# A change to a kernel

A Trainium2 kernel in Tile. Each change is traced through the code before it is run; then its result is given, and at the end why.

## The inputs

From the reference program:

~~~python
D_MODEL = 1024
BATCH = 1
SEQ = 2048
DEPTH = 1
N_MIXERS = 2
NORM_EPS = 1e-6
GLA_HEADS = 4
GLA_DK = D_MODEL // 2
GLA_DV = D_MODEL
GLA_DK_HEAD = GLA_DK // GLA_HEADS
GLA_DV_HEAD = GLA_DV // GLA_HEADS
GLA_RANK = 16
GLA_TAU = 16.0
GLA_CHUNK = 64
GLA_IN = 2 * GLA_DK + GLA_DV + GLA_RANK + GLA_DV
DSW_HEADS = 16
DSW_HEAD_DIM = D_MODEL // DSW_HEADS
DSW_WIDTH = DSW_HEADS * DSW_HEAD_DIM
DSW_GROUPS = ((128, 1), (512, 4), (2048, 16))
N_GROUPS = len(DSW_GROUPS)
DSW_IN = N_GROUPS * 3 * DSW_WIDTH + DSW_WIDTH
REL_BUCKETS = 32
REL_MAX_DIST = 2048
D_MIX = D_MODEL
M_HEADS = 4
M_DH = 96
M_W = M_HEADS * M_DH
M_CHUNK = 64
M_CONV = 4
A_HEADS = 6
A_KV = 2
A_DH = 64
A_W = A_HEADS * A_DH
A_KVW = A_KV * A_DH
WINDOW = 128
S_HEADS = 4
S_DH = 64
S_W = S_HEADS * S_DH
S_BLOCK = 128
EPS = 1e-6
SPLITS = (M_W, M_W, M_HEADS, M_HEADS, M_W,
          A_W, A_KVW, A_KVW, A_W,
          S_W, S_W, S_W, S_W)
N_IN = int(sum(SPLITS))
_drawn_inputs = setup_inputs
def setup_inputs(seed=0):
    out = dict(first_inputs(seed))
    for name, value in second_inputs(seed + 1).items():
        if name != "x":
            out[name + "_2"] = value
    return out
def setup_inputs(seed=0):
    import zlib
    import numpy as np
    out = dict(_drawn_inputs(seed))
    spreads = {}
    factors = {'g_post_2': 4.102,
     'm_conv_b_2': 6.072,
     'm_b_i_2': 64.0,
     'm_b_f_2': 24.224,
     'm_norm_g_2': 5.266,
     'm_skip_2': 8.0,
     'a_sinks_2': 25.303}
    for name, (base, spread) in spreads.items():
        noise = np.random.default_rng([zlib.crc32(name.encode()), seed]).standard_normal(out[name].shape)
        drawn = base * np.exp(spread * noise) if base else spread * noise
        out[name] = __import__('jax').numpy.asarray(drawn.astype(out[name].dtype))
    for name, factor in factors.items():
        out[name] = (out[name] * factor).astype(out[name].dtype)
    return out
~~~

## The kernel

This version passes the check below. Parts that the changes do not touch are left out, as marked.

~~~python
from contextlib import ExitStack
import numpy as np
import concourse.bass as bass
import concourse.tile as tile
from concourse import mybir
F32 = mybir.dt.float32
F32R = mybir.dt.float32r
BF16 = mybir.dt.bfloat16
U8 = mybir.dt.uint8
AF = mybir.ActivationFunctionType
OP = mybir.AluOpType
AX = mybir.AxisListType
PSUM = bass.MemoryType.PSUM
DRAM = bass.MemoryType.DRAM
S = 2048
D = 1024
T = 256
# ... lines 18 to 23 stand in the diff
        nc = self.nc
        P = self.pool
        self.cp = P("cp", 1)
        self.sp = P("stage", 2)
# ... lines 28 to 30 left out
        self.hT = [dram(f"hT{t}", [128, NK, T]) for t in range(NT)]
        self.oT = [dram(f"oT{t}", [128, NK, T]) for t in range(NT)]
        self.h2T = [dram(f"h2T{t}", [128, NK, T]) for t in range(NT)]
        self.yT = [dram(f"yT{t}", [128, NK, T]) for t in range(NT)]
# ... lines 35 to 37 left out
        self.rows = dram("rows", [2, 4, S])
# ... lines 39 to 42 left out
        self.ident = cp.tile([128, 128], F32, name="ident")
        nc.vector.tensor_scalar(self.ident, io, 0.0, None, op0=OP.is_equal)
# ... lines 45 to 51 left out
    def pool(self, name, bufs, space=None):
        kw = {} if space is None else dict(space=space)
        if space is not DRAM:
            kw["reuse_waits"] = "tile"
        return self.ctx.enter_context(self.tc.tile_pool(name=name, bufs=bufs, **kw))
    def scratch(self, ctx, name, bufs):
        return ctx.enter_context(self.tc.tile_pool(name=name, bufs=bufs, side="right", reuse_waits="tile"))
    def phase(self, ctx, name, halves=4, hf=1, pool_lo=(), **banks):
        tp = lambda n, **kw: ctx.enter_context(self.tc.tile_pool(name=n, reuse_waits="tile", **kw))
        self.banks = banks
        self.pp = tp("ps_" + name, bufs=1, space=PSUM)
        self.wp = tp("w_" + name, bufs=1)
        self.hp = tp("h_" + name, bufs=halves)
        self.hf, self.pool_lo = hf, pool_lo
        return tp("sb_" + name, bufs=2)
# ... lines 67 to 74 left out
    def act(self, out, src, func, **kw):
        i = self.nc.scalar.activation(out, src, func, **kw).ins
        self.behind(i, self.tab)
        self.acts.append(i)
    def ps(self, tag, shape):
        return self.pp.tile(shape, F32, name=tag, tag=tag, bufs=self.banks[tag])
    def split(self, hi, lo, src, eng=None):
        nc = self.nc
        nc.gpsimd.tensor_scalar(hi, src, 1.0, 0.0, op0=OP.mult, op1=OP.add)
        (eng or nc.vector).tensor_tensor(lo, src, hi.bitcast(F32), op=OP.subtract)
    def weights(self, src, name, n=256):
        nc = self.nc
        hi = self.wp.tile([128, NK, n], F32R, name=name + "h")
        lo = self.wp.tile([128, NK, n], F32R, name=name + "l")
        for j in range(0, NK, 2):
            st = self.sp.tile([128, 2, n], F32, name="stage", tag="stage")
# ... lines 91 to 96 stand in the diff
        return self.split_h(h)
    def split_h(self, h):
        nc = self.nc
        his, los = [], []
        for j in range(0, NK, 4):
            hi = self.hp.tile([128, 4, T], F32R, name="hh", tag="hh")
            lo = self.hp.tile([128, 4, T], F32R, name="hl", tag="hl")
            self.split(hi, lo, h[:, j:j + 4, :], nc.gpsimd if j in self.pool_lo else None)
# ... lines 105 to 108 left out
        mm = self.nc.tensor.matmul
# ... lines 110 to 114 left out
    def rstd(self, out, ss, n):
        nc = self.nc
        self.act(out, ss, AF.Ln, bias=self.epsc, scale=1.0 / n)
        self.act(out, out, AF.Exp, scale=-0.5)
    def silu_col(self, src, n, name):
        nc = self.nc
        e = self.cp.tile([128, n], F32, name=name)
        self.act(e, src, AF.Exp, scale=-1.0)
        self.act(e, e, AF.Ln, bias=self.onec)
        self.act(e, e, AF.Exp, scale=-1.0)
        nc.vector.tensor_tensor(e, src, e, op=OP.mult)
        return e
    def matvec(self, pool, w, c, col0, n, bufs=2):
        nc = self.nc
        acc = pool.tile([128, n], F32, name="mvacc", tag="mvacc", bufs=1)
        for k in range(NK):
            wt = pool.tile([128, n], F32, name="mvw", tag="mvw", bufs=bufs)
            nc.sync.dma_start(wt, w[k * 128:(k + 1) * 128, col0:col0 + n])
            for j in range(0, n, 512):
                if k == 0:
                    nc.vector.tensor_scalar(acc[:, j:j + 512], wt[:, j:j + 512], c[:, 0:1], None, op0=OP.mult)
                else:
                    nc.vector.scalar_tensor_tensor(acc[:, j:j + 512], wt[:, j:j + 512], c[:, k:k + 1],
                                                   acc[:, j:j + 512], op0=OP.mult, op1=OP.add)
        return acc
    def mod_cols(self, pool, w, c, bias, g, name):
        nc, cp = self.nc, self.cp
        G = cp.tile([128, NK], F32, name=name + "G")
        B = cp.tile([128, NK], F32, name=name + "B")
        pt = self.ps("tr", [128, 2 * NK])
        for half in range(2):
            acc = self.matvec(pool, w, c, half * D, D, 6)
            for j in range(NK):
                nc.tensor.matmul(pt[:, half * NK + j:half * NK + j + 1], acc[:, j * 128:(j + 1) * 128], self.onec,
                                 start=True, stop=True)
        nc.vector.tensor_tensor(B, pt[:, 0:NK], bias[:, 0:NK], op=OP.add)
        nc.vector.scalar_tensor_tensor(G, pt[:, NK:2 * NK], 1.0, bias[:, NK:2 * NK], op0=OP.add, op1=OP.add)
# ... lines 152 to 154 left out
        nc, cp, I = self.nc, self.cp, self.I
# ... lines 156 to 160 left out
    def make_h(self, h, xs, G, B):
        nc = self.nc
        for k in range(0, NK, 2):
            pt = self.ps("mm", [128, 2, T])
# ... lines 165 to 168 left out
            for kk in range(2):
                if kk == 0:
                    nc.scalar.activation(h[:, k + kk, :], pt[:, kk, :], AF.Identity,
                                         bias=B[:, k + kk:k + kk + 1], scale=G[:, k + kk:k + kk + 1])
# ... lines 173 to 176 left out
    def x_tile(self, wk, i):
# ... lines 178 to 180 left out
        sq = wk.tile([128, D], BF16, name="xsq", tag="xsq", bufs=1)
        ss = wk.tile([128, 1], F32, name="xss", tag="xss", bufs=2)
        nc.scalar.activation(sq, x, AF.Square, accum_out=ss)
# ... lines 184 to 203 left out
    def gla_pass(self, p, first):
        nc, tc, I = self.nc, self.tc, self.I
        with ExitStack() as ctx:
# ... lines 207 to 209 left out
            wq = self.weights(gw[p, 0], "wq")
            wk_ = self.weights(gw[p, 1], "wk")
# ... lines 212 to 215 left out
            for t in range(NT):
                if first:
                    h = self.hp.tile([128, NK, T], F32, name="hf", tag="hf", bufs=self.hf)
                    self.make_h(h, [self.x_tile(wk, t * 2 + i) for i in range(2)], self.G1, self.B1)
                    nc.sync.dma_start(self.hT[t], h)
                    hs = self.split_h(h)
                else:
                    hs = self.load_h(self.hT[t])
# ... lines 224 to 226 left out
    def late_mod(self, wk, j):
        nc, I = self.nc, self.I
        w, c, col = (I["ada_w"], self.ca, 2 * D + j * 512) if j < 2 else (I["mod2_w"], self.ca2, (j - 2) * 512)
        acc = self.matvec(wk, w, c, col, 512)
        if 2 <= j < 6:
            pt = self.ps("tr", [128, 4])
# ... lines 233 to 237 left out
            else:
                G = self.G2[:, i0:i0 + 4]
# ... lines 240 to 242 left out
        pt = self.ps("tr", [1, 512])
        nc.tensor.matmul(pt, self.onec, acc, start=True, stop=True)
        row = wk.tile([1, 512], F32, name="row", tag="row", bufs=1)
        src, dst = (I["gate_b1"], self.gate1) if j < 2 else (I["gate_b2"], self.gate2)
        cs = slice((j % 2) * 512, (j % 2) * 512 + 512)
        nc.sync.dma_start(row, src[0:1, cs])
        nc.vector.tensor_tensor(row, pt, row, op=OP.add)
# ... lines 250 to 254 left out
    def gla_tile(self, wk, p, t, hs, wq, wk_, wv0, wv1, wr0, wr1, ST):
        nc = self.nc
        mm = nc.tensor.matmul
# ... lines 258 to 265 left out
            pv = self.ps("mm", [128, 272])
# ... lines 267 to 269 left out
        pg = self.ps("tr", [16, T])
# ... lines 271 to 273 left out
        pa = self.ps("mm", [128, 2, T])
# ... lines 275 to 280 left out
        self.act(laf, laf, AF.Exp, scale=-1.0)
        self.act(laf, laf, AF.Ln, bias=self.onec)
# ... lines 283 to 289 left out
        self.act(E1, bm, AF.Exp, scale=1.0 / 16)
        self.act(bm, bm, AF.Exp, scale=-1.0 / 16)
# ... lines 292 to 296 left out
        self.act(dlf, dlf, AF.Exp, scale=-1.0 / 16)
        sc = 128.0 ** -0.5
        pq = self.ps("mm", [128, 2, T])
# ... lines 300 to 309 left out
        pk = self.ps("mm", [128, 2, T])
# ... lines 311 to 324 left out
            pv = self.ps("mm", [128, 256])
# ... lines 326 to 329 left out
            pr = self.ps("mm", [128, 2, 256])
# ... lines 331 to 342 left out
        pT = self.ps("tr", [128, 4, 128])
        for a in range(4):
            nc.tensor.transpose(pT[:, a, :], kS[:, a, :, :], self.ident)
        kT = wk.tile([128, 4, 128], F32, name="kT", tag="kT", bufs=1)
        nc.scalar.activation(kT, pT, AF.Copy)
        oT = wk.tile([128, 4, T], F32, name="oT", tag="oT", bufs=1)
        for i in range(2):
            po = self.ps("po", [128, 2, 256])
# ... lines 351 to 366 left out
            ss = wk.tile([128, 2], F32, name="ss", tag="ss")
# ... lines 368 to 375 left out
            pO = self.ps("tr", [128, 2, 2, 128])
# ... lines 377 to 384 left out
    def block1(self):
        nc, tc, I = self.nc, self.tc, self.I
# ... lines 387 to 391 left out
        with ExitStack() as ctx:
            self.banks = dict(tr=1)
            self.pp = ctx.enter_context(self.tc.tile_pool(name="ps_mv", bufs=1, space=PSUM, reuse_waits="tile"))
# ... lines 395 to 407 left out
    def out1_pass(self):
        nc, I = self.nc, self.I
        with ExitStack() as ctx:
            wk = self.phase(ctx, "out1", mm=4, tr=2)
            W = [self.weights(I["w_out1"][j], f"wo{j}") for j in range(4)]
# ... lines 413 to 417 left out
            for t in range(NT):
                hs = self.load_h(self.oT[t])
                xs = []
                for i in range(2):
# ... lines 422 to 425 left out
                    for half in range(2):
                        py = self.ps("mm", [128, 512])
                        for j in range(2):
                            self.dense3(py[:, j * 256:(j + 1) * 256], hs, slice(i * 128, i * 128 + 128),
                                        W[2 * half + j], slice(0, 256))
                        cs = slice(half * 512, half * 512 + 512)
                        nc.vector.tensor_tensor(xr[:, cs], py, gate[:, cs], op=OP.mult)
                        nc.gpsimd.tensor_tensor(xr[:, cs], xr[:, cs], x[:, cs], op=OP.add)
                    st = wk.tile([128, 4], F32, name="st", tag="st")
                    sq = wk.tile([128, D], BF16, name="sq", tag="sq", bufs=1)
                    nc.scalar.activation(sq, xr, AF.Square, accum_out=st[:, 0:1])
                    self.rstd(st[:, 1:2], st[:, 0:1], D)
                    nc.vector.scalar_tensor_tensor(x, xr, st[:, 1:2], fg, op0=OP.mult, op1=OP.mult)
                    nc.sync.dma_start(self.x1[r0:r0 + 128, :], x)
                    nc.scalar.activation(sq, x, AF.Square, accum_out=st[:, 2:3])
                    self.rstd(st[:, 3:4], st[:, 2:3], D)
                    xn = wk.tile([128, D], F32, name="xn", tag="xn", bufs=4)
                    nc.vector.tensor_scalar(xn, x, st[:, 3:4], None, op0=OP.mult)
                    xs.append(xn)
                if prev is not None:
                    self.put_h2(wk, t - 1, prev)
                prev = xs
            self.put_h2(wk, NT - 1, prev)
    def put_h2(self, wk, t, xs):
        h = wk.tile([128, NK, T], F32, name="h2", tag="h2", bufs=1)
        self.make_h(h, xs, self.G2, self.B2)
        self.nc.sync.dma_start(self.h2T[t], h)
    def fm(self, out, W, c0, hs):
        self.dense3(out, W, slice(c0, c0 + 128), hs, slice(0, T))
    def stack_k(self, ka, kb, pk, cols):
        nc = self.nc
        nc.scalar.activation(ka[0:64, cols], pk[0:64, :], AF.Copy)
        nc.scalar.activation(kb[64:128, cols], pk[64:128, :], AF.Copy)
        nc.vector.tensor_tensor(ka[64:128, cols], pk[0:64, :], ka[0:64, cols].bitcast(F32), op=OP.subtract)
        nc.vector.tensor_tensor(kb[0:64, cols], pk[64:128, :], kb[64:128, cols].bitcast(F32), op=OP.subtract)
    def stack_q(self, qs, pq):
        nc = self.nc
        for h in range(2):
            own, other = slice(h * 64, h * 64 + 64), slice(64 - h * 64, 128 - h * 64)
            nc.scalar.activation(qs[own, h, :], pq[own, :], AF.Copy)
            nc.scalar.activation(qs[other, h, :], pq[own, :], AF.Copy)
            nc.vector.tensor_tensor(qs[own, 2 + h, :], pq[own, :], qs[own, h, :].bitcast(F32), op=OP.subtract)
            nc.gpsimd.memset(qs[other, 2 + h, :].bitcast(F32), 0.0)
    def qk(self, out, qs, h, qt, ks):
        mm = self.nc.tensor.matmul
        mm(out, qs[:, h, qt], ks, start=True, stop=False)
        mm(out, qs[:, 2 + h, qt], ks, start=False, stop=True)
    def stick_pass(self):
        nc, I = self.nc, self.I
        mm = nc.tensor.matmul
        with ExitStack() as ctx:
            wk = self.phase(ctx, "stick", halves=3, mm=2, z=2, aT=2, po0=1, po1=1)
            self.table("sigmoid_and_others")
            wk_ = self.weights(I["c_w"][1], "sk")
            wq = self.weights(I["c_w"][0], "sq")
            wv = self.weights(I["c_wx"], "sv", 264)
            wz = self.weights(I["c_w"][2], "sz")
            kst = [wk.tile([128, S], F32R, name=f"kst{h}", tag=f"kst{h}", bufs=1) for h in range(4)]
            v = wk.tile([128, S // 128, 256], F32, name="sv", tag="sv", bufs=1)
# ... lines 485 to 518 stand in the diff
        po = self.ps(f"po{b}", [128, 128])
        carry = [None, None]
        end = (n + 1) * 128
        first = True
        while end > 0:
            w = min(512, end)
            s0 = end - w
            nb = w // 128
            aTs = []
            for h in range(2):
                pz = self.ps("z", [128, w])
                ks = kst[2 * b + h][:, s0:end]
                self.qk(pz, q, h, slice(i * 128, i * 128 + 128), ks)
                be = wk.tile([128, 512], F32, name="be", tag="be", bufs=4)
                ke = wk.tile([128, 516], F32, name="ke", tag="ke", bufs=4)
                self.act(ke[:, 0:w], pz, AF.Sigmoid, scale=-0.125)
                self.act(be[:, 0:w], pz, AF.Sigmoid, scale=0.125)
                if first:
                    for tl, fill in ((ke, 1.0), (be, 0.0)):
# ... lines 538 to 540 left out
                    nc.gpsimd.memset(ke[:, w:w + 1], 1.0)
                else:
                    nc.gpsimd.tensor_scalar(ke[:, w:w + 1], carry[h], 1.0, 0.0, op0=OP.mult, op1=OP.add)
                nc.vector.tensor_tensor_scan(ke[:, 0:w][:, ::-1], ke[:, 0:w][:, ::-1], zero.to_broadcast([128, w]),
                                             ke[:, w:w + 1], op0=OP.mult, op1=OP.add)
# ... lines 546 to 552 stand in the diff
                aT = wk.tile([128, 4, 128], F32, name="aT", tag="aT", bufs=3)
                if h == 0:
                    nc.scalar.activation(aT[:, 0:nb, :], pa[:, 0:nb, :], AF.Copy)
                else:
                    nc.vector.tensor_copy(aT[:, 0:nb, :], pa[:, 0:nb, :])
                aTs.append(aT)
            for j in range(nb):
                for h in range(2):
                    c = (2 * b + h) * 64
                    mm(po[h * 64:h * 64 + 64, :], v[:, s0 // 128 + j, c:c + 64], aTs[h][:, j, :],
# ... lines 563 to 569 stand in the diff
        self.act(tmp, tmp, AF.Ln, bias=self.onec)
        self.act(tmp, tmp, AF.Exp, scale=-1.0)
        nc.vector.tensor_tensor(out, src, tmp, op=OP.mult)
# ... lines 573 to 579 stand in the diff
            self.bcast(sink, I["sinks"][0:1, :])
            rel = wk.tile([128, 256], F32, name="rel", tag="rel", bufs=1)
            nc.gpsimd.iota(rel, pattern=[[-1, 256]], base=128, channel_multiplier=1,
                           allow_small_or_imprecise_dtypes=True)
            bias = wk.tile([128, 3, 2, 256], F32, name="bias", tag="bias", bufs=1)
            for g in range(3):
                for kv in range(2):
                    bt = bias[:, g, kv, :]
                    nc.vector.tensor_scalar(bt, rel, -float(np.float32(2.0 ** (-8.0 * (kv * 3 + g + 1) / 6))), None,
                                            op0=OP.mult)
                    nc.gpsimd.affine_select(bt, bt, pattern=[[-1, 256]], compare_op=OP.is_ge, fill=-1e30, base=128,
# ... lines 591 to 638 stand in the diff
        lo = 128 if n == 0 else 0
        nb = 1 if n == 0 else 2
        mx = wk.tile([128, 6], F32, name="mx", tag="mx")
        den = wk.tile([128, 6], F32, name="den", tag="den")
        es = wk.tile([128, 6], F32, name="es", tag="es")
        ss = []
        for g in range(3):
            p = self.ps("sc", [128, 2, 256])
            for kv in range(2):
                ks = kst[kv][:, i * 128 + lo:i * 128 + 256]
                self.qk(p[:, kv, lo:], qs[g], kv, slice(i * 128, i * 128 + 128), ks)
            s = wk.tile([128, 2, 256], F32, name="s", tag="s", bufs=6)
            nc.vector.scalar_tensor_tensor(s[:, :, lo:], p[:, :, lo:], 0.125, bias[:, g, :, lo:],
# ... lines 652 to 657 stand in the diff
        for g in range(3):
            for kv in range(2):
                j = 2 * g + kv
                self.act(ss[g][:, kv, lo:], ss[g][:, kv, lo:], AF.Exp, bias=mx[:, j:j + 1],
                                     accum_out=den[:, j:j + 1])
        self.act(es, es, AF.Exp)
        nc.vector.tensor_tensor(den, den, es, op=OP.add)
        nc.vector.reciprocal(den, den)
# ... lines 666 to 671 stand in the diff
            for kv in range(2):
                pt = self.ps("pT", [128, 3, 128])
                for g in range(3):
                    nc.tensor.transpose(pt[:, g, :], ss[g][:, kv, sb * 128:(sb + 1) * 128], self.ident)
                pT = wk.tile([128, 3, 128], F32, name="pT", tag="pT", bufs=4)
                if kv == 0:
                    nc.scalar.activation(pT, pt, AF.Copy)
# ... lines 679 to 689 stand in the diff
        one = lambda n, s: wk.tile(s, F32, name=n, tag=n, bufs=1)
        bif = one("bif", [128, 8])
        self.bcast(bif, I["m_bif"][0:1, :])
        g = one("gate8", [128, NC, 8])
        nc.vector.tensor_tensor(g, self.gsm, bif[:, None, :].to_broadcast([128, NC, 8]), op=OP.add)
        x, e = g[:, :, 4:8], one("ge", [128, NC, 4])
        nc.scalar.activation(e, x, AF.Abs)
        self.act(e, e, AF.Exp, scale=-1.0)
        self.act(e, e, AF.Ln, bias=self.onec)
        nc.vector.scalar_tensor_tensor(x, x, 0.0, e, op0=OP.min, op1=OP.subtract)
        rm = one("rmask", [4, 4, 128])
        nc.gpsimd.memset(rm, 1.0)
        nc.gpsimd.memset(rm[:, :, 0:1], 0.0)
        mp = one("mprev", [4, NC + 1])
        nc.vector.memset(mp[:, 0:1], 0.0)
        self.mst = self.cp.tile([128, NC, 3, 4], F32, name="mst")
        self.mtmp = g, rm, mp
    def mlstm_stats(self, wk, c0):
        nc = self.nc
# ... lines 709 to 744 stand in the diff
        with ExitStack() as ctx:
            wk = self.phase(ctx, "mlstm", mm=2, qk=1, st=1, nu=1, tr=2, kv=1)
            W = [self.weights(I["e_w"][j], f"mw{j}") for j in range(4)]
            W.append(self.weights(I["e_wh"], "mw4", 128))
            one = lambda n, s: wk.tile(s, F32, name=n, tag=n, bufs=1)
            def const(key, shape):
                t = one("c_" + key, shape)
                nc.sync.dma_start(t, I[key])
                return t
# ... lines 754 to 790 stand in the diff
                    for j in range(3):
                        nc.tensor.transpose(pt[:, j, :], vf[:, j, i * 128:(i + 1) * 128], self.ident)
                    v = wk.tile([128, 4, 98], F32, name="v", tag="v", bufs=3)
                    nc.gpsimd.memset(v[:, :, 96:97], 1.0)
                    nc.vector.tensor_copy(v[:, :, 0:96], pt.rearrange("p j c -> p (j c)").rearrange(
                        "p (h e) -> p h e", h=4))
                    vs.append(v)
                qT = wk.tile([96, 4, T], F32, name="qT", tag="qT")
                kT = wk.tile([96, 4, T], F32, name="kT", tag="kT")
                for w, dst, scale in ((wk_, kT, 1.0), (wq, qT, 96.0 ** -0.5)):
                    for hp in range(2):
                        p = self.ps("qk", [96, 2, T])
                        for hh in range(2):
                            blocks = MBLK[2 * hp + hh]
                            for n, (idx, blk) in enumerate(blocks):
                                mm(p[:, hh, :], w[:, idx, :], cu[:, blk, :], start=n == 0, stop=n == len(blocks) - 1)
                        if hp == 0:
# ... lines 808 to 828 stand in the diff
        nc.gpsimd.affine_select(w, w, pattern=[[0, 4], [1, 128]], compare_op=OP.is_ge, fill=0.0, base=0,
                                channel_multiplier=-1)
        ps = self.ps("st", [128, 4, 128])
# ... lines 832 to 845 stand in the diff
                nc.tensor.transpose(pt[:, h, :], kT[:, h, tok], self.ident[0:96, 0:96])
            kw = wk.tile([128, 4, 96], F32, name="kw", tag="kw", bufs=1)
            nc.vector.tensor_tensor(kw, pt, mst[:, c, 1, :, None].to_broadcast([128, 4, 96]), op=OP.mult)
            pk = self.ps("kv", [96, 4, 97])
# ... lines 850 to 875 stand in the diff
            nc.tensor.transpose(pt[:, j, :], hf[:, j * 128:(j + 1) * 128], self.ident)
        for j in range(3):
            yj = y[:, j, tok]
# ... lines 879 to 885 stand in the diff
            wk = self.phase(ctx, "out2", mm=6)
            W = [self.weights(I["w_out2"][j], f"wp{j}") for j in range(4)]
            gg = wk.tile([128, D], F32, name="gg2", tag="gg2", bufs=1)
            self.bcast(gg, self.gate2[0:1, :])
            for t in range(NT):
                hs = self.load_h(self.yT[t])
                for i in range(2):
# ... lines 893 to 895 left out
                    st = wk.tile([128, 4], F32, name="st", tag="st")
                    sq = wk.tile([128, D], BF16, name="sq", tag="sq", bufs=1)
                    pys = []
                    for half in range(2):
                        py = self.ps("mm", [128, 512])
                        for j in range(2):
                            self.dense3(py[:, j * 256:(j + 1) * 256], hs, slice(i * 128, i * 128 + 128),
                                        W[2 * half + j], slice(0, 256))
                        nc.scalar.activation(sq[:, half * 512:half * 512 + 512], py, AF.Square,
                                             accum_out=st[:, half:half + 1])
                        pys.append(py)
                    nc.vector.tensor_tensor(st[:, 2:3], st[:, 0:1], st[:, 1:2], op=OP.add)
                    self.rstd(st[:, 3:4], st[:, 2:3], D)
                    y = wk.tile([128, D], F32, name="y", tag="y", bufs=3)
                    for half in range(2):
                        cs = slice(half * 512, half * 512 + 512)
                        nc.vector.scalar_tensor_tensor(y[:, cs], pys[half], st[:, 3:4], gg[:, cs],
                                                       op0=OP.mult, op1=OP.mult)
                        nc.gpsimd.tensor_tensor(y[:, cs], y[:, cs], x[:, cs], op=OP.add)
# ... lines 915 to 922 left out
def prep(inp):
    f = lambda a: np.ascontiguousarray(np.asarray(a))
    col = lambda a: f(np.asarray(a).reshape(-1, 128).T)
    W = {}
# ... lines 927 to 935 left out
    for p in range(2):
        h0, h1 = 2 * p, 2 * p + 1
        gw.append([units(r(h0 * 128, 256)), units(r(512 + h0 * 128, 256)),
# ... lines 939 to 969 left out
        W[key] = col(inp[name][0])
# ... lines 971 to 977 left out
        W[key] = pad
# ... lines 979 to 986 left out
def kernel(**inputs):
# ... lines 988 to 990 left out
    W = prep(inputs)
    I, arrays = {}, {}
    for key, a in W.items():
        arrays[f"in_{key}"] = a
        I[key] = nc.dram_tensor(f"in_{key}", a.shape, mybir.dt.from_np(a.dtype), kind="ExternalInput").ap()
# ... lines 996 to 1000 left out
~~~

## The check

Each version is built for the chip and then run in the instruction-level simulator with its race detector on. The run must end, and the outputs must be finite and agree with the reference within bounds. A version can fail by a data race, a semaphore race, a deadlock, NaN or inf, wrong values, a read of memory that it has not written, or a refusal by the build. The simulator fills memory that was never written with NaN and refuses most reads of bytes that still belong to an earlier tile. Tile gives a tile its slot at its first write; tiles of one tag take their slots in the order in which the code first writes them, while other ready work may be reordered; a deadlock over slots is found when the kernel is built.

## Change 1, to the kernel above

~~~diff
--- before.py
+++ after.py
@@ -18,6 +18,17 @@
 NT = S // T
 NK = D // 128
 EPS = 1e-6
+def interleave(a, na, b, nb):
+    ia = ib = 0
+    while a is not None or b is not None:
+        if b is None or (a is not None and ia * nb <= ib * na):
+            if next(a, StopIteration) is StopIteration:
+                a = None
+            ia += 1
+        else:
+            if next(b, StopIteration) is StopIteration:
+                b = None
+            ib += 1
 class K:
     def __init__(self, tc, I, O, ctx):
         self.tc, self.nc, self.I, self.O, self.ctx = tc, tc.nc, I, O, ctx
@@ -91,6 +102,19 @@
             nc.sync.dma_start(st, src[:, j:j + 2, :])
             self.split(hi[:, j:j + 2, :], lo[:, j:j + 2, :], st)
         return [hi[:, k, :] for k in range(NK)], [lo[:, k, :] for k in range(NK)]
+    def pipeline(self, src, dense, nd, mix, nm):
+        hs = self.load_h(src[0])
+        def both(t):
+            nonlocal hs
+            h = hs
+            for n, _ in enumerate(dense(t, h)):
+                if n == 1 and t + 1 < NT:
+                    hs = self.load_h(src[t + 1])
+                yield
+        for _ in both(0):
+            pass
+        for t in range(NT):
+            interleave(mix(t), nm(t), both(t + 1) if t + 1 < NT else None, nd)
     def load_h(self, src):
         h = self.hp.tile([128, NK, T], F32, name="hf", tag="hf", bufs=self.hf)
         self.nc.sync.dma_start(h, src)
@@ -485,34 +509,46 @@
             self.nmul = 0
             zero = self.cp.tile([128, 1], F32, name="zero")
             nc.vector.memset(zero, 0.0)
-            for t in range(NT):
-                hs = self.load_h(self.h2T[t])
-                qs, sz = [], wk.tile([128, 2, T], F32, name="sz", tag="sz")
+            st = {}
+            def dense(t, hs):
+                p = self.ps("mm", [128, 2, T])
                 for b in range(2):
-                    p = self.ps("mm", [128, T])
-                    self.fm(p, wk_, b * 128, hs)
-                    self.stack_k(kst[2 * b], kst[2 * b + 1], p, slice(t * T, t * T + T))
+                    self.fm(p[:, b, :], wk_, b * 128, hs)
+                    yield
                 for b in range(2):
-                    p = self.ps("mm", [128, T])
-                    self.fm(p, wq, b * 128, hs)
+                    self.stack_k(kst[2 * b], kst[2 * b + 1], p[:, b, :], slice(t * T, t * T + T))
+                p = self.ps("mm", [128, 2, T])
+                for b in range(2):
+                    self.fm(p[:, b, :], wq, b * 128, hs)
+                    yield
+                qs = []
+                for b in range(2):
                     q = wk.tile([128, 4, T], F32R, name=f"q{b}", tag=f"q{b}")
-                    self.stack_q(q, p)
+                    self.stack_q(q, p[:, b, :])
                     qs.append(q)
                 for i in range(2):
                     p = self.ps("mm", [128, 264])
                     self.dense3(p, hs, slice(i * 128, i * 128 + 128), wv, slice(0, 264))
                     nc.scalar.activation(v[:, 2 * t + i, :], p[:, 0:256], AF.Copy)
                     nc.vector.tensor_copy(self.gsm[:, 2 * t + i, :], p[:, 256:264])
+                    yield
                 pz = self.ps("mm", [128, 2, T])
                 for b in range(2):
                     self.fm(pz[:, b, :], wz, b * 128, hs)
+                    yield
+                sz = wk.tile([128, 2, T], F32, name="sz", tag="sz")
                 self.act(sz, pz, AF.Sigmoid)
                 nc.vector.tensor_tensor(sz, pz, sz, op=OP.mult)
+                st[t] = qs, sz
+            def mix(t):
+                qs, sz = st.pop(t)
                 y = wk.tile([128, 2, T], F32, name="ys", tag="ys", bufs=1)
                 for i in range(2):
-                    for b in range(2):
-                        self.stick_rows(wk, 2 * t + i, b, qs[b], i, kst, v, zero, y, sz)
+                    rows = [self.stick_rows(wk, 2 * t + i, b, qs[b], i, kst, v, zero, y, sz) for b in range(2)]
+                    for _ in zip(*rows):
+                        yield
                 nc.sync.dma_start(self.yT[t][:, 6:8, :], y)
+            self.pipeline(self.h2T, dense, 8, mix, lambda t: sum((2 * t + i) // 4 + 1 for i in range(2)))
     def stick_rows(self, wk, n, b, q, i, kst, v, zero, y, sz):
         nc = self.nc
         mm = nc.tensor.matmul
@@ -546,7 +582,9 @@
                 eng = nc.gpsimd if self.nmul % 4 == 3 else nc.vector
                 self.nmul += 1
                 eng.tensor_tensor(be[:, 0:w], be[:, 0:w], ke[:, 1:w + 1], op=OP.mult)
-                carry[h] = ke[:, 0:1]
+                if s0:
+                    carry[h] = wk.tile([128, 1], F32, name="carry", tag="carry", bufs=8)
+                    nc.gpsimd.tensor_scalar(carry[h], ke[:, 0:1], 1.0, 0.0, op0=OP.mult, op1=OP.add)
                 pa = self.ps("aT", [128, 4, 128])
                 for j in range(nb):
                     nc.tensor.transpose(pa[:, j, :], be[:, j * 128:(j + 1) * 128], self.ident)
@@ -563,7 +601,10 @@
                        start=first and j == 0, stop=s0 == 0 and j == nb - 1)
             first = False
             end = s0
-        nc.vector.tensor_tensor(y[:, b, i * 128:i * 128 + 128], po, sz[:, b, i * 128:i * 128 + 128], op=OP.mult)
+            if end == 0:
+                sl = slice(i * 128, i * 128 + 128)
+                nc.vector.tensor_tensor(y[:, b, sl], po, sz[:, b, sl], op=OP.mult)
+            yield
     def silu_exp(self, out, src, tmp):
         nc = self.nc
         self.act(tmp, src, AF.Exp, scale=-1.0)
@@ -573,7 +614,7 @@
     def swa_pass(self):
         nc, I = self.nc, self.I
         with ExitStack() as ctx:
-            wk = self.phase(ctx, "swa", pool_lo=(4,), mm=2, sc=2, pT=2, po=1, tr=1)
+            wk = self.phase(ctx, "swa", pool_lo=(4,), mm=3, sc=2, pT=2, po=1)
             self.table("natural_log_exp_and_others")
             W = [self.weights(I["d_w"][j], f"aw{j}") for j in range(4)]
             sink = wk.tile([128, 6], F32, name="sink", tag="sink", bufs=1)
@@ -591,48 +632,60 @@
                                             channel_multiplier=1)
                     nc.gpsimd.affine_select(bt, bt, pattern=[[1, 256]], compare_op=OP.is_gt, fill=-1e30, base=0,
                                             channel_multiplier=-1)
-            kold, v = None, {}
-            for t in range(NT):
-                hs = self.load_h(self.h2T[t])
-                p = self.ps("mm", [128, T])
-                self.fm(p, W[1], 128, hs)
-                kst = [wk.tile([128, T + 128], F32R, name=f"akst{h}", tag=f"akst{h}") for h in range(2)]
-                self.stack_k(kst[0], kst[1], p, slice(128, T + 128))
+            kst, v, st = {}, {}, {}
+            def dense(t, hs):
+                p = self.ps("mm", [128, 2, T])
+                self.fm(p[:, 0, :], W[1], 128, hs)
+                yield
+                self.fm(p[:, 1, :], W[2], 0, hs)
+                yield
+                kst[t] = [wk.tile([128, T + 128], F32R, name=f"akst{h}", tag=f"akst{h}") for h in range(2)]
+                self.stack_k(kst[t][0], kst[t][1], p[:, 0, :], slice(128, T + 128))
                 if t:
                     for h in range(2):
-                        nc.gpsimd.tensor_scalar(kst[h][:, 0:128], kold[h][:, T:T + 128].bitcast(F32), 1.0, 0.0,
-                                                op0=OP.mult, op1=OP.add)
-                kold = kst
-                p = self.ps("mm", [128, T])
-                self.fm(p, W[2], 0, hs)
+                        nc.gpsimd.tensor_scalar(kst[t][h][:, 0:128], kst[t - 1][h][:, T:T + 128].bitcast(F32),
+                                                1.0, 0.0, op0=OP.mult, op1=OP.add)
                 vf = wk.tile([128, T], F32, name="vf", tag="vf", bufs=1)
-                nc.scalar.activation(vf, p, AF.Copy)
-                pt = self.ps("tr", [128, 2, 128])
+                nc.scalar.activation(vf, p[:, 1, :], AF.Copy)
+                qs, sz = [], wk.tile([128, 3, T], F32, name="az", tag="az")
+                p = self.ps("mm", [128, 2, T])
+                for g in range(2):
+                    self.fm(p[:, g, :], W[0], g * 128, hs)
+                    yield
+                for g in range(2):
+                    qs.append(wk.tile([128, 4, T], F32R, name=f"q{g}", tag=f"q{g}"))
+                    self.stack_q(qs[g], p[:, g, :])
+                pt = self.ps("pT", [128, 2, 128])
                 for i in range(2):
                     nc.tensor.transpose(pt[:, i, :], vf[:, i * 128:(i + 1) * 128], self.ident)
                 for i in range(2):
                     v[2 * t + i] = wk.tile([128, 128], F32, name="av", tag="av", bufs=5)
                     nc.vector.tensor_copy(v[2 * t + i], pt[:, i, :])
-                qs = []
-                for g in range(3):
-                    p = self.ps("mm", [128, T])
-                    self.fm(p, W[g // 2], (g % 2) * 128, hs)
-                    q = wk.tile([128, 4, T], F32R, name=f"q{g}", tag=f"q{g}")
-                    self.stack_q(q, p)
-                    qs.append(q)
-                sz = wk.tile([128, 3, T], F32, name="az", tag="az")
-                for g in range(3):
-                    p = self.ps("mm", [128, T])
-                    self.fm(p, W[2 + (g + 1) // 2], ((g + 1) % 2) * 128, hs)
-                    self.silu_exp(sz[:, g, :], p, sz[:, g, :])
+                p = self.ps("mm", [128, 2, T])
+                self.fm(p[:, 0, :], W[1], 0, hs)
+                yield
+                self.fm(p[:, 1, :], W[2], 128, hs)
+                yield
+                qs.append(wk.tile([128, 4, T], F32R, name="q2", tag="q2"))
+                self.stack_q(qs[2], p[:, 0, :])
+                self.silu_exp(sz[:, 0, :], p[:, 1, :], sz[:, 0, :])
+                p = self.ps("mm", [128, 2, T])
+                for g in range(2):
+                    self.fm(p[:, g, :], W[3], g * 128, hs)
+                    yield
+                self.silu_exp(sz[:, 1:3, :], p, sz[:, 1:3, :])
+                st[t] = qs, sz
+            def mix(t):
+                qs, sz = st.pop(t)
                 y = wk.tile([128, 3, T], F32, name="ya", tag="ya", bufs=1)
-                for i in range(2):
-                    self.swa_rows(wk, 2 * t + i, i, qs, kst, v, bias, sink, y, sz)
-                nc.sync.dma_start(self.yT[t][:, 3:6, :], y)
                 if t == 0:
                     self.mlstm_gates(wk)
+                for i in range(2):
+                    yield from self.swa_rows(wk, 2 * t + i, i, qs, kst[t], v, bias, sink, y, sz)
+                nc.sync.dma_start(self.yT[t][:, 3:6, :], y)
                 if 2 <= t < 6:
-                    self.mlstm_stats(wk, (t - 2) * 4)
+                    yield from self.mlstm_stats(wk, (t - 2) * 4)
+            self.pipeline(self.h2T, dense, 8, mix, lambda t: 18 + 4 * (2 <= t < 6))
     def swa_rows(self, wk, n, i, qs, kst, v, bias, sink, y, sz):
         nc = self.nc
         mm = nc.tensor.matmul
@@ -652,6 +705,7 @@
                                            op0=OP.mult, op1=OP.add)
             nc.vector.tensor_reduce(mx[:, 2 * g:2 * g + 2], s[:, :, lo:], axis=AX.X, op=OP.max)
             ss.append(s)
+            yield
         nc.vector.tensor_tensor(mx, mx, sink, op=OP.max)
         nc.vector.tensor_scalar(mx, mx, -1.0, None, op0=OP.mult)
         nc.vector.tensor_tensor(es, sink, mx, op=OP.add)
@@ -666,6 +720,7 @@
         for g in range(3):
             nc.gpsimd.tensor_tensor(ss[g][:, :, lo:], ss[g][:, :, lo:],
                                     den[:, 2 * g:2 * g + 2, None].to_broadcast([128, 2, 256 - lo]), op=OP.mult)
+        yield
         po = self.ps("po", [128, 3, 128])
         pTs = {}
         for sb in range(2 - nb, 2):
@@ -679,11 +734,13 @@
                 else:
                     nc.vector.tensor_copy(pT, pt)
                 pTs[sb, kv] = pT
+                yield
         for sb in range(2 - nb, 2):
             for kv in range(2):
                 mm(po[kv * 64:kv * 64 + 64, :, :], v[n - 1 + sb][:, kv * 64:kv * 64 + 64], pTs[sb, kv],
                    start=sb == 2 - nb, stop=sb == 1)
         nc.vector.tensor_tensor(y[:, :, i * 128:i * 128 + 128], po, sz[:, :, i * 128:i * 128 + 128], op=OP.mult)
+        yield
     def mlstm_gates(self, wk):
         nc, I = self.nc, self.I
         NC = S // 128
@@ -709,36 +766,38 @@
         one = lambda n, s: wk.tile(s, F32, name=n, tag=n, bufs=1)
         g, rm, mp = self.mtmp
         flat = lambda a: a.rearrange("p c t -> p (c t)")
-        if True:
-            li, b, m = one("liR", [4, 4, 128]), one("lfR", [4, 4, 128]), one("mR", [4, 4, 128])
-            for half, dst in ((0, li), (4, b)):
-                pt = self.ps("tr", [4, 4, 128])
-                for j in range(4):
-                    nc.tensor.transpose(pt[:, j, :], g[:, c0 + j, half:half + 4], self.ident)
-                nc.vector.tensor_copy(dst, pt)
-            nc.vector.tensor_tensor_scan(flat(m), flat(b), flat(li), mp[:, c0:c0 + 1], op0=OP.add, op1=OP.max)
-            nc.vector.tensor_copy(mp[:, c0 + 1:c0 + 5], m[:, :, 127])
-            nc.vector.tensor_tensor_scan(flat(b), flat(rm), flat(b), 0.0, op0=OP.mult, op1=OP.add)
-            pt = self.ps("tr", [128, 4, 3, 4])
-            def columns(j, src):
-                for c in range(4):
-                    nc.tensor.transpose(pt[:, c, j, :], src[:, c, :], self.ident[0:4, 0:4])
-            nc.vector.tensor_tensor(li, li, b, op=OP.subtract)
-            columns(0, li)
-            nc.vector.tensor_tensor(b, b, m, op=OP.subtract)
-            ts = slice(c0 * 128, c0 * 128 + 512)
-            nc.sync.dma_start(self.rows[0][:, ts], flat(b))
-            ws = one("wsR", [4, 4, 128])
-            nc.vector.tensor_tensor(ws, li, b[:, :, 127:128].to_broadcast([4, 4, 128]), op=OP.add)
-            self.act(ws, ws, AF.Exp)
-            columns(1, ws)
-            win = one("winR", [4, 4, 128])
-            nc.vector.tensor_tensor(win, b, mp[:, c0:c0 + 4, None].to_broadcast([4, 4, 128]), op=OP.add)
-            self.act(win, win, AF.Exp)
-            nc.sync.dma_start(self.rows[1][:, ts], flat(win))
-            self.act(m, m, AF.Exp, scale=-1.0)
-            columns(2, m)
-            nc.vector.tensor_copy(self.mst[:, c0:c0 + 4], pt)
+        li, b, m = one("liR", [4, 4, 128]), one("lfR", [4, 4, 128]), one("mR", [4, 4, 128])
+        for half, dst in ((0, li), (4, b)):
+            pt = self.ps("pT", [4, 4, 128])
+            for j in range(4):
+                nc.tensor.transpose(pt[:, j, :], g[:, c0 + j, half:half + 4], self.ident)
+            nc.vector.tensor_copy(dst, pt)
+        yield
+        nc.vector.tensor_tensor_scan(flat(m), flat(b), flat(li), mp[:, c0:c0 + 1], op0=OP.add, op1=OP.max)
+        nc.vector.tensor_copy(mp[:, c0 + 1:c0 + 5], m[:, :, 127])
+        nc.vector.tensor_tensor_scan(flat(b), flat(rm), flat(b), 0.0, op0=OP.mult, op1=OP.add)
+        pt = self.ps("pT", [128, 4, 3, 4])
+        def columns(j, src):
+            for c in range(4):
+                nc.tensor.transpose(pt[:, c, j, :], src[:, c, :], self.ident[0:4, 0:4])
+        nc.vector.tensor_tensor(li, li, b, op=OP.subtract)
+        columns(0, li)
+        nc.vector.tensor_tensor(b, b, m, op=OP.subtract)
+        ts = slice(c0 * 128, c0 * 128 + 512)
+        nc.sync.dma_start(self.rows[0][:, ts], flat(b))
+        yield
+        ws = one("wsR", [4, 4, 128])
+        nc.vector.tensor_tensor(ws, li, b[:, :, 127:128].to_broadcast([4, 4, 128]), op=OP.add)
+        self.act(ws, ws, AF.Exp)
+        columns(1, ws)
+        yield
+        win = one("winR", [4, 4, 128])
+        nc.vector.tensor_tensor(win, b, mp[:, c0:c0 + 4, None].to_broadcast([4, 4, 128]), op=OP.add)
+        self.act(win, win, AF.Exp)
+        nc.sync.dma_start(self.rows[1][:, ts], flat(win))
+        self.act(m, m, AF.Exp, scale=-1.0)
+        columns(2, m)
+        nc.vector.tensor_copy(self.mst[:, c0:c0 + 4], pt)
     def mlstm_pass(self):
         nc, I = self.nc, self.I
         mm = nc.tensor.matmul
@@ -754,37 +813,56 @@
             cw, cb = const("m_cw", [128, 3, 4]), const("m_cb", [128, 3])
             hg, sk = const("m_hg", [128, 3]), const("m_sk", [128, 3])
             wq, wk_ = const("m_wq", [128, 6, 96]), const("m_wk", [128, 6, 96])
-            ub_old = None
-            Cs = None
-            for t in range(NT):
-                hs = self.load_h(self.h2T[t])
+            st, ubs, Cs = {}, {}, [None]
+            def dense(t, hs):
                 bc = []
                 for j in range(2):
                     bc.append(wk.tile([128, 4, T], F32, name=f"bc{j}", tag=f"bc{j}", bufs=2 - j))
                     nc.sync.dma_start(bc[j], self.rows[j:j + 1, :, t * T:t * T + T].to_broadcast([128, 4, T]))
-                ub = wk.tile([128, 3, T + 3], F32, name="ub", tag="ub")
+                ub = ubs[t] = wk.tile([128, 3, T + 3], F32, name="ub", tag="ub")
                 if t == 0:
                     nc.gpsimd.memset(ub[:, :, 0:3], 0.0)
                 else:
-                    nc.gpsimd.tensor_copy(ub[:, :, 0:3], ub_old[:, :, T:T + 3])
-                ub_old = ub
+                    nc.gpsimd.tensor_copy(ub[:, :, 0:3], ubs[t - 1][:, :, T:T + 3])
                 cu = wk.tile([128, 3, T], F32, name="cu", tag="cu")
                 ca = wk.tile([128, 3, T], F32, name="ca", tag="ca", bufs=1)
-                for j in range(3):
-                    p = self.ps("mm", [128, T])
-                    self.fm(p, W[j // 2], (j % 2) * 128, hs)
-                    nc.scalar.activation(ub[:, j, 3:T + 3], p, AF.Copy)
+                vf = wk.tile([128, 3, T], F32, name="vf", tag="vf", bufs=1)
+                sz = wk.tile([128, 3, T], F32, name="mz", tag="mz")
+                def conv(j):
                     a = ca[:, j, :]
                     nc.vector.tensor_scalar(a, ub[:, j, 0:T], cw[:, j, 0:1], cb[:, j:j + 1], op0=OP.mult, op1=OP.add)
                     for k in range(1, 4):
                         nc.vector.scalar_tensor_tensor(a, ub[:, j, k:T + k], cw[:, j, k:k + 1], a,
                                                        op0=OP.mult, op1=OP.add)
+                p = self.ps("mm", [128, 2, T])
+                for j in range(2):
+                    self.fm(p[:, j, :], W[0], j * 128, hs)
+                    yield
+                nc.scalar.activation(ub[:, 0:2, 3:T + 3], p, AF.Copy)
+                conv(0)
+                conv(1)
+                p = self.ps("mm", [128, 2, T])
+                for j in range(2):
+                    self.fm(p[:, j, :], W[1], j * 128, hs)
+                    yield
+                nc.scalar.activation(ub[:, 2, 3:T + 3], p[:, 0, :], AF.Copy)
+                conv(2)
                 self.silu_exp(cu, ca, cu)
-                vf = wk.tile([128, 3, T], F32, name="vf", tag="vf", bufs=1)
-                for j in range(3):
-                    p = self.ps("mm", [128, T])
-                    self.fm(p, W[(3 + j) // 2], ((3 + j) % 2) * 128, hs)
-                    nc.scalar.activation(vf[:, j, :], p, AF.Copy)
+                nc.scalar.activation(vf[:, 0, :], p[:, 1, :], AF.Copy)
+                p = self.ps("mm", [128, 2, T])
+                for j in range(2):
+                    self.fm(p[:, j, :], W[2], j * 128, hs)
+                    yield
+                nc.scalar.activation(vf[:, 1:3, :], p, AF.Copy)
+                p = self.ps("mm", [128, 2, T])
+                for j in range(2):
+                    self.fm(p[:, j, :], W[3], j * 128, hs)
+                    yield
+                self.silu_exp(sz[:, 0:2, :], p, sz[:, 0:2, :])
+                p = self.ps("mm", [128, T])
+                self.fm(p, W[4], 0, hs)
+                self.silu_exp(sz[:, 2, :], p, sz[:, 2, :])
+                yield
                 vs = []
                 for i in range(2):
                     pt = self.ps("tr", [128, 3, 128])
@@ -808,21 +886,22 @@
                             nc.scalar.activation(dst[:, 0:2, :], p, AF.Copy, scale=scale)
                         else:
                             nc.vector.tensor_scalar(dst[:, 2:4, :], p, scale, None, op0=OP.mult)
-                sz = wk.tile([128, 3, T], F32, name="mz", tag="mz")
-                for j in range(3):
-                    p = self.ps("mm", [128, T])
-                    self.fm(p, W[(6 + j) // 2], ((6 + j) % 2) * 128, hs)
-                    self.silu_exp(sz[:, j, :], p, sz[:, j, :])
+                        yield
+                st[t] = qT, kT, vs, bc, cu, sz
+            def mix(t):
+                qT, kT, vs, bc, cu, sz = st.pop(t)
                 y = wk.tile([128, 3, T], F32, name="ym", tag="ym", bufs=1)
                 for i in range(2):
-                    Cs = self.mlstm_chunk(wk, 2 * t + i, i, qT, kT, vs[i], bc, Cs, cu, y, sz, hg, sk)
+                    yield from self.mlstm_chunk(wk, 2 * t + i, i, qT, kT, vs[i], bc, Cs, cu, y, sz, hg, sk)
                 nc.sync.dma_start(self.yT[t][:, 0:3, :], y)
+            self.pipeline(self.h2T, dense, 13, mix, lambda t: 10)
     def mlstm_chunk(self, wk, c, i, qT, kT, v, bc, Cs, cu, y, sz, hg, sk):
         nc = self.nc
         mm = nc.tensor.matmul
         tok = slice(i * 128, i * 128 + 128)
         mst = self.mst
         last = c == S // 128 - 1
+        Co = Cs[0]
         w = wk.tile([128, 4, 128], F32, name="w", tag="w")
         for h in range(4):
             self.act(w[:, h, :], bc[0][:, h, tok], AF.Exp, bias=mst[:, c, 0, h:h + 1])
@@ -832,14 +911,16 @@
         for h in range(4):
             mm(ps[:, h, :], kT[:, h, tok], qT[:, h, tok], start=True, stop=True)
         nc.vector.tensor_tensor(w, ps, w, op=OP.mult)
+        yield
         pn = self.ps("nu", [128, 4, 97])
-        if Cs is not None:
+        if Co is not None:
             qw = wk.tile([96, 4, 128], F32, name="qw", tag="qw", bufs=1)
             nc.gpsimd.tensor_tensor(qw, qT[:, :, tok], bc[1][0:96, :, tok], op=OP.mult)
         for h in range(4):
-            mm(pn[:, h, :], w[:, h, :], v[:, h, 0:97], start=True, stop=Cs is None)
-            if Cs is not None:
-                mm(pn[:, h, :], qw[:, h, :], Cs[:, h, :], start=False, stop=True)
+            mm(pn[:, h, :], w[:, h, :], v[:, h, 0:97], start=True, stop=Co is None)
+            if Co is not None:
+                mm(pn[:, h, :], qw[:, h, :], Co[:, h, :], start=False, stop=True)
+        yield
         if not last:
             pt = self.ps("tr", [128, 4, 96])
             for h in range(4):
@@ -850,26 +931,26 @@
             for h in range(4):
                 mm(pk[:, h, :], kw[:, h, :], v[:, h, 0:97], start=True, stop=True)
             Cn = wk.tile([96, 4, 97], F32, name="Cn", tag="Cn")
-            if Cs is None:
+            if Co is None:
                 nc.vector.tensor_copy(Cn, pk)
             else:
-                nc.gpsimd.tensor_tensor(Cn, Cs, bc[1][0:96, :, i * 128 + 127:i * 128 + 128].to_broadcast([96, 4, 97]),
+                nc.gpsimd.tensor_tensor(Cn, Co, bc[1][0:96, :, i * 128 + 127:i * 128 + 128].to_broadcast([96, 4, 97]),
                                         op=OP.mult)
                 nc.vector.tensor_tensor(Cn, pk, Cn, op=OP.add)
-        else:
-            Cn = None
-        sm = wk.tile([128, 4, 4], F32, name="sm", tag="sm")
-        r, ss, d, hn = sm[:, 0, :], sm[:, 1, :], sm[:, 2, :], wk.tile([128, 4, 96], F32, name="hn", tag="hn")
-        for h in range(4):
-            nc.scalar.activation(hn[:, h, :], pn[:, h, 0:96], AF.Square, accum_out=ss[:, h:h + 1])
+            Cs[0] = Cn
+            yield
+        sm = wk.tile([128, 2, 4], F32, name="sm", tag="sm")
+        d, ss, hn = sm[:, 0, :], sm[:, 1, :], wk.tile([128, 4, 96], F32, name="hn", tag="hn", bufs=1)
+        sq = wk.tile([128, 96], BF16, name="sq", tag="sq", bufs=1)
         nc.scalar.activation(d, pn[:, :, 96], AF.Abs)
         nc.vector.tensor_tensor(d, d, mst[:, c, 2, :], op=OP.max)
-        nc.vector.reciprocal(r, d)
-        nc.vector.tensor_tensor(d, r, r, op=OP.mult)
-        nc.vector.tensor_tensor(ss, ss, d, op=OP.mult)
+        nc.vector.reciprocal(d, d)
+        nc.vector.tensor_tensor(hn, pn[:, :, 0:96], d[:, :, None].to_broadcast([128, 4, 96]), op=OP.mult)
+        for h in range(4):
+            nc.scalar.activation(sq, hn[:, h, :], AF.Square, accum_out=ss[:, h:h + 1])
         self.rstd(ss, ss, 96)
-        nc.vector.tensor_tensor(r, r, ss, op=OP.mult)
-        nc.vector.tensor_tensor(hn, pn[:, :, 0:96], r[:, :, None].to_broadcast([128, 4, 96]), op=OP.mult)
+        nc.gpsimd.tensor_tensor(hn, hn, ss[:, :, None].to_broadcast([128, 4, 96]), op=OP.mult)
+        yield
         pt = self.ps("tr", [128, 3, 128])
         hf = hn.rearrange("p h e -> p (h e)")
         for j in range(3):
@@ -879,7 +960,7 @@
             nc.scalar.activation(yj, cu[:, j, tok], AF.Copy, scale=sk[:, j:j + 1])
             nc.vector.scalar_tensor_tensor(yj, pt[:, j, :], hg[:, j:j + 1], yj, op0=OP.mult, op1=OP.add)
         nc.gpsimd.tensor_tensor(y[:, :, tok], y[:, :, tok], sz[:, :, tok], op=OP.mult)
-        return Cn
+        yield
     def out2_pass(self):
         nc, I = self.nc, self.I
         with ExitStack() as ctx:
~~~

### Trace

1. Hunks in order.
   - `interleave` is a Python-level merger of two generators.
   - `pipeline` runs `dense(t+1)` beside `mix(t)` and calls `load_h` early (tags hf, hh, hl).
   - Stick: `dense`/`mix`, mm tiles now [128,2,T], `sz` allocated later, rows of b=0 and b=1 zipped, new tag carry (bufs 8), y product moved into the loop.
   - Swa: banks mm=3, sc=2, pT=2, po=1; tr is gone; `kst` is a dict.
   - `mlstm_gates` moves before the rows; `mlstm_stats` becomes a generator on pT.
   - Mlstm: `dense`/`mix`, `Cs` as a list, sm [128,2,4], hn bufs 1, new sq in bf16, norm order changed.

2. `interleave`. With b None it always steps a. With a None the condition is false and b steps. It ends only when both are exhausted, so `st[t] = ...`, which follows the last yield in two of the dense bodies, still runs. `st.pop(t)` in `mix(t)` therefore finds its entry. `both(0)` is exhausted by the for loop. `h = hs` in `both(t+1)` runs at its first next, after `both(t)` has set `hs` at n == 1. For t = 7 no load is made.

3. Is early `load_h` a slot deadlock in stick, with `halves=3`? hs(0) takes two hh and two hl slots. The load at n == 1 writes hs(1)[0] in the third, and hs(1)[1] needs hs(0)[0] released. Its readers are the rest of `dense(0)`, later in the code. Those matmuls need mm slots (freed by `stack_k`, `stack_q`, the copies and sz) and q, sz slots; none needs hs(1)[1]. The split simply becomes ready later. hf (one slot) of t+2 waits for the split of t+1, which waits only for `dense(t)`. No cycle.

4. Two feature groups now share one bank: `self.fm(p[:, 0, :]...)`, then `p[:, 1, :]`. Can the second group's start clear the first group's written-bits while it is open? That would happen if the k >= 4 matmuls of group 0 waited for the late half and group 1 went first. Same-bank instructions of one tile are tracked at bank level, and two TensorE writes keep queue order. Group 0 is complete first; the PSUM page of the Trainium skill says a start clears bits, not data, so the finished sums remain. The tile is 2*256*4 = 2048 bytes, one bank.

5. Stick double buffers. q0, q1 and sz have two slots: `dense(t+1)` needs those of t-1, whose readers in `mix(t-1)` are already traced. kst columns (t+1)*256 onward are written while `mix(t)` reads up to (t+1)*256. `v[:, 2t+2..]` is likewise disjoint.

6. `zip(*rows)`. Both generators of one n yield n//4+1 times: 1 for n=0, 2 for n=4, 4 for n=15. When rows[0] ends, rows[1] is suspended at its last yield with no work left, because the y product stands before that yield. po0 and po1 are separate banks. Within each, the heads lie on partitions 0-63 and 64-127, different quadrants, so their starts do not clear each other.

7. carry. At n=15, s0 runs 1536, 1024, 512, 0. The first three write a carry from `ke[:, 0:1]`, after the scan; the next block reads it before rebinding. Four are live, at most eight while being replaced. Block s0=0 makes none and nobody reads one. The operands are SBUF fp32, legal on GpSimd. Space grows by at most a few hundred bytes; the total cannot be formed because constants are left out.

8. Swa banks: 3+2+2+1 = 8. Every printed `tr` use reached here is renamed: the vf transposes and both `mlstm_stats` tiles. `mlstm_gates` has no PSUM tile. The body of `bcast` is left out.

9. Swa weights. k is W[1] at 128, v is W[2] at 0, q0 and q1 are W[0], q2 is W[1] at 0. Old sz: g=0 W[2] at 128, g=1 W[3] at 0, g=2 W[3] at 128. The new order matches, and `sz[:, 1:3, :]` and p are both [128,2,256].

10. Swa lifetimes. av has 5 slots: `mix(t)` needs v[2t-1], v[2t], v[2t+1], and dense adds v[2t+2], v[2t+3], five exactly. The last reuses v[2t-2], last read in `mix(t-1)`. akst(t+1) reuses t-1, whose final readers are `mix(t-1)` and the copy in `dense(t)`. Columns 0:128 of kst[0] are unwritten, but n=0 has `lo = 128` and n=1 starts at column 128.

11. pT with two slots: the stats tile [128,4,3,4] stays open over two yields while dense may take the other for vf. The dense tile drains into av slots already free; the stats tile depends on no pT after it. Both finish. `mlstm_gates` at t=0 precedes `mlstm_stats` at t=2, and stick writes `gsm`.

12. Mlstm weights: u is W[0] at 0 and 128, then W[1] at 0; v is W[1] at 128, then W[2]; z is W[3], then W[4]. This equals the old indices. `conv(0)` and `conv(1)` follow the write of `ub[:, 0:2, 3:]`, `conv(2)` follows that of j=2, and the left three columns are written first.

13. bc1 has one slot (`bufs=2 - j`). `dense(t+1)` writes it while `mix(t)` still has to read bc1(t) for qw and Cn. Could this close a cycle? `dense(t+1)` never reads bc1, and `mix(t)` reads no tile of `dense(t+1)`. So the DMA becomes ready after chunk 2t+1. Its sync-queue neighbours, the load of hs(t+2) and the y store, do not depend on it and can be scheduled first.

14. v has 3 slots and two per tile. v(t+1)[1] needs v(t)[0] freed by chunk 2t. With 10 against 13, dense reaches the vs code at ib=9, when mix has taken ia=7 steps (6*13=78 <= 90), so chunk 2t is already traced. The shared tr tag is thus in a drainable order. Trips: t=0 has no readers of bc1 in chunk 0; chunk 15 writes no Cn.

15. `Cs[0]` is read at chunk start and set before the next chunk. Cn's two slots suffice, since Cn(c-2) is last read in chunk c-1.

16. Norm. The old form was pn*r*rstd(ss*r^2), with r = 1/d. Now hn = pn*r, ss = sum of hn^2, hn *= rstd(ss). Identical algebra without r*r. All of hn, ss and d are written before being read. sq is bf16 but the sum goes to an fp32 `accum_out`, the form that `out2_pass` uses. The GpSimd product has SBUF operands only; the PSUM read of pn for hn is on VectorE with one PSUM input.

17. Weighing. Nothing found fails. The riskiest accesses are the first writes that precede in code the last readers of the slot's old tile: bc1 and the third hh slot. They close because `mix(t)` and the rest of `dense(t)` depend on neither. The two-group banks close by bank-level order. The forecast is a pass; the remaining risk is unseen space and the builder's scheduling.

Verdict before the run: it passes the check (chance of passing: 85 in 100).

### Result

The version passed the check.

## Why change 1 passed

A near version deadlocked:

~~~text
DeadlockException: Deadlock detected!
Tile stage_15965 (needed by I-15966, InstDMACopy from kernel.py::102) is waiting for a slot of tag 'stage' (without tag= or offset=, a tile's tag is its name) of pool 'stage' (bufs=2); all of that tag's slots are held by stage_15957, stage_15961.
Tile ke_11782 (needed by I-11785, InstTensorScalarPtr from kernel.py::579) is waiting for a slot of tag 'ke' (without tag= or offset=, a tile's tag is its name) of pool 'sb_stick' (bufs=4); all of that tag's slots are held by ke_11622, ke_11643, ke_11673, ke_11694.
[cut]
~~~

From that version to this one:

~~~diff
--- before.py
+++ after.py
@@ -583,5 +583,7 @@
                 self.nmul += 1
                 eng.tensor_tensor(be[:, 0:w], be[:, 0:w], ke[:, 1:w + 1], op=OP.mult)
-                carry[h] = ke[:, 0:1]
+                if s0:
+                    carry[h] = wk.tile([128, 1], F32, name="carry", tag="carry", bufs=8)
+                    nc.gpsimd.tensor_scalar(carry[h], ke[:, 0:1], 1.0, 0.0, op0=OP.mult, op1=OP.add)
                 pa = self.ps("aT", [128, 4, 128])
                 for j in range(nb):
~~~

The weak place is the carry between blocks of `stick_rows`. `for _ in zip(*rows)` now traces the b=0 and b=1 rows alternately, so one step first-writes four `ke` tiles, and `ke` has `bufs=4`.

In the near version `carry[h] = ke[:, 0:1]` kept each of those tiles live until the same row's next block. At the first row with two blocks (n=4), the next b=0, h=0 `ke` is the fifth. The oldest slot is freed only after `nc.gpsimd.tensor_scalar(ke[:, w:w + 1], carry[h], ...)`, and that instruction writes the fifth tile. It waits on itself. The message agrees: `ke_11782`, needed by an InstTensorScalarPtr, waits while four `ke` tiles hold every slot. The `stage` entry is likely later weight loading stuck behind this.

The new lines copy `ke[:, 0:1]` into a `carry` tile in the same block, so all readers of a `ke` precede the next block's. Four carries are live between steps and `bufs=8` leaves room. `if s0:` skips the last block, whose carry nobody reads.

In the old kernel the alias was safe: rows ran one after another, two `ke` per block, so the third and fourth slots were free for the next block. The rule, slots at first write in code order, comes from the stated check.

On a chip. No chip run of this version is shown, and a pass in the simulator leaves that open.

The trace in hindsight. The trace missed the real risk. Step 7 counted live `carry` tiles and checked operands, but never the four `ke` slots under the zipped rows, which is what the copy exists for; step 17 then named bc1 and the third hh slot as riskiest. Two steps are false in part. Step 2 says `st[t] = ...` follows the last yield "in two of the dense bodies"; it does so in all three (stick, swa, mlstm). Step 17 names the third hh slot, which by step 3 is free; the half that waits for an old tile is `hs(1)[1]`. The result settles the open slot doubts of steps 3, 11, 13 and 14 for the build. Step 4 rested on `dense3`, whose body is left out; step 8 left `bcast` open; step 13 leaned on the scheduler reordering ready work.

To carry over. When generators that share a tag are interleaved, recount for each tag how many tiles stay live until a read that writes the next tile of that tag, aliases such as a carried slice included, against `bufs`.
